# A change to a kernel

A Trainium2 kernel in Tile for eight cores. Each change is traced through the code before it is run; then its result is given, and at the end why.

## The inputs

From the reference program:

~~~python
D_MODEL = 1024
BATCH = 1
SEQ = 1024
DEPTH = 2
N_MIXERS = 2
N_GLA = (DEPTH + 1) // 2
N_DIFF = DEPTH // 2
GLA_HEADS = 4
GLA_DK = D_MODEL // 2
GLA_DV = D_MODEL
GLA_HK = GLA_DK // GLA_HEADS
GLA_HV = GLA_DV // GLA_HEADS
GLA_GATE_RANK = 16
GLA_TAU = 16.0
GLA_CHUNK = 64
DIFF_HEADS = 8
DIFF_HEAD_DIM = D_MODEL // (2 * DIFF_HEADS)
Q_BLOCK = 128
D_FF = -(-8 * D_MODEL // (3 * 256)) * 256
NORM_EPS = 1e-6
SUBLN_EPS = 1e-5
kernel_name = "hybrid_gla_diffattn_swiglu"
_drawn_inputs = setup_float32
def setup_float32(seed: int = 0) -> dict:
    key = jax.random.key(0)
    ks = jax.random.split(key, 20)
    D = D_MODEL
    def w(k, shape, fan_in):
        return jax.random.normal(k, shape, jnp.float32) * fan_in ** -0.5
    def gain(k, shape):
        return 1.0 + 0.02 * jax.random.normal(k, shape, jnp.float32)
    gla_in_w = 2 * GLA_DK + 2 * GLA_DV
    return {
        "x": jax.random.normal(ks[0], (BATCH, SEQ, D), jnp.float32),
        "gla_w_in": w(ks[1], (N_GLA, D, gla_in_w), D),
        "gla_w_gate_a": w(ks[2], (N_GLA, D, GLA_GATE_RANK), D),
        "gla_w_gate_b": w(ks[3], (N_GLA, GLA_GATE_RANK, GLA_DK), GLA_GATE_RANK),
        "gla_b_gate": 0.1 * jax.random.normal(ks[4], (N_GLA, GLA_DK), jnp.float32),
        "gla_norm": gain(ks[5], (N_GLA, GLA_HV)),
        "gla_w_out": w(ks[6], (N_GLA, GLA_DV, D), GLA_DV),
        "diff_w_in": w(ks[7], (N_DIFF, D, 3 * D), D),
        "diff_lam_q1": 0.1 * jax.random.normal(ks[8], (N_DIFF, DIFF_HEAD_DIM), jnp.float32),
        "diff_lam_k1": 0.1 * jax.random.normal(ks[9], (N_DIFF, DIFF_HEAD_DIM), jnp.float32),
        "diff_lam_q2": 0.1 * jax.random.normal(ks[10], (N_DIFF, DIFF_HEAD_DIM), jnp.float32),
        "diff_lam_k2": 0.1 * jax.random.normal(ks[11], (N_DIFF, DIFF_HEAD_DIM), jnp.float32),
        "diff_norm": gain(ks[12], (N_DIFF, 2 * DIFF_HEAD_DIM)),
        "diff_w_out": w(ks[13], (N_DIFF, D, D), D),
        "norm_mixer": gain(ks[14], (DEPTH, D)),
        "norm_ffn": gain(ks[15], (DEPTH, D)),
        "ffn_w_in": w(ks[16], (DEPTH, D, 2 * D_FF), D),
        "ffn_w_out": w(ks[17], (DEPTH, D_FF, D), D_FF),
        "norm_final": gain(ks[18], (D,)),
    }
def setup_float32(seed=0):
    import zlib
    import numpy as np
    out = dict(_drawn_inputs(seed))
    spreads = {}
    factors = {'gla_norm': 3.797,
     'diff_lam_k1': 8.0,
     'diff_lam_q2': 8.0,
     'diff_norm': 6.419,
     'norm_ffn': 2.761,
     'norm_final': 2.902}
    for name, (base, spread) in spreads.items():
        noise = np.random.default_rng([zlib.crc32(name.encode()), seed]).standard_normal(out[name].shape)
        drawn = base * np.exp(spread * noise) if base else spread * noise
        out[name] = __import__('jax').numpy.asarray(drawn.astype(out[name].dtype))
    for name, factor in factors.items():
        out[name] = (out[name] * factor).astype(out[name].dtype)
    return out
def setup_inputs():
    return {k: jnp.asarray(v).astype(jnp.bfloat16) for k, v in setup_float32(0).items()}
~~~

## The kernel

This version passes the check below.

~~~python
import math
import ml_dtypes
import numpy as np
from concourse import bass, mybir
from concourse.libnrt import ArmIdentity
from concourse.replica_groups import get_dma_mask_from_physical
BF = mybir.dt.bfloat16
F32 = mybir.dt.float32
ACT = mybir.ActivationFunctionType
ALU = mybir.AluOpType
AX = mybir.AxisListType
GROUPS = [list(range(8))]
LAMBDA_INIT = 0.8 - 0.6 * math.exp(-0.3)
F0 = 256
F1 = 96
def input_shard_spec():
    return {"x": (None, ("core_a", "core_b", "hbm"), None)}
def kernel(tc, ins, outs):
    nc = tc.nc
    out = outs[0]
    pid = nc.sync.partition_id()
    from contextlib import ExitStack
    with ExitStack() as ctx:
        cpool = ctx.enter_context(tc.sbuf_pool(name="consts", bufs=1))
        wpool = ctx.enter_context(tc.sbuf_pool(name="weights", bufs=1))
        apool = ctx.enter_context(tc.sbuf_pool(name="acts", bufs=1))
        ptp = ctx.enter_context(tc.psum_pool(name="ptp", bufs=1))
        ctx.enter_context(tc.manual_schedule(
                engines={mybir.EngineType.Pool, mybir.EngineType.PE, mybir.EngineType.DVE, mybir.EngineType.Activation}
            ))
        pstack = ctx.enter_context(ExitStack())
        mm = {}
        def psum_layout(**bufs):
            pstack.close()
            for nme, n in bufs.items():
                mm[nme] = pstack.enter_context(tc.psum_pool(name=f"ps_{nme}", bufs=n, reuse_waits="tile"))
        def bank(dt=F32, shape=None):
            return mm["bank"].tile(shape or [128, 512], dt, name="bank", tag="bank")
        psum_layout(bank=7)
        wsrc = cpool.tile([128, 512], BF, name="wsrc")
        nc.vector.memset(wsrc[:], 0.5)
        def warm(n):
            ps = bank()
            for i in range(n):
                nc.tensor.matmul(ps[:], lhsT=wsrc[:, 0:128], rhs=wsrc[:], start=(i == 0), stop=(i == n - 1))
        warm(7)
        eye = np.eye(128, dtype=np.float32)
        tri_ki = np.triu(np.ones((128, 128), np.float32))
        neg_qk = np.where(np.tril(np.ones((128, 128))) > 0, 0.0, -1e30).astype(np.float32)
        cstb_np = np.concatenate([eye, neg_qk, neg_qk.T, tri_ki], axis=1).astype(ml_dtypes.bfloat16)
        cstb_d = nc.inline_tensor(np.ascontiguousarray(cstb_np))
        cst_d = nc.inline_tensor(np.ascontiguousarray(eye))
        cstb = cpool.tile([128, 512], BF, name="cstb")
        nc.scalar.dma_start(out=cstb[:], in_=cstb_d[:, :])
        cst = cpool.tile([128, 128], F32, name="cst")
        ident_f = cst[:, 0:128]
        ident = cstb[:, 0:128]
        negqk = cstb[:, 128:256]
        negkq = cstb[:, 256:384]
        tri = cstb[:, 384:512]
        def sync_load(out, in_, gate=None):
            ld = nc.sync.dma_start(out=out, in_=in_)
            if gate is not None:
                tc.add_manual_dep(
                    ld.ins,
                    gate.ins.name,
                    mybir.DependencyInfo(mybir.DependencyClass.Sync, mybir.DependencyReason.DATA),
                    reason="weights queue behind the exchange",
                )
            return ld
        xraw = cpool.tile([128, 1024], BF, name="xraw")
        nc.sync.dma_start(out=xraw[:], in_=ins["x"][0])
        NM = 16
        vrow = cpool.tile([NM, 128], BF, name="vrow")
        nc.scalar.dma_start(out=vrow[:], in_=ins["norm_mixer"].rearrange("a (k p) -> (a k) p", p=128))
        NV = 20
        vrow2 = cpool.tile([NV, 128], BF, name="vrow2")
        head = pid // 2
        gw = ins["gla_w_in"][0].rearrange("(k p) c -> p k c", p=128)
        wvz = wpool.tile([128, 8, 144], BF, name="wvz")
        nc.sync.dma_start(out=wvz[:, :, 0:128], in_=gw[:, :, bass.ds(pid * 128 + 1024, 128)])
        nc.scalar.dma_start(
            out=wvz[:, :, 128:144],
            in_=ins["gla_w_gate_a"][0].rearrange("(k p) c -> p k c", p=128),
        )
        nc.scalar.dma_start(out=vrow2[0:16, :], in_=ins["norm_ffn"].rearrange("a (k p) -> (a k) p", p=128))
        nc.scalar.dma_start(out=vrow2[16:17, :], in_=ins["diff_norm"][:, :])
        nc.scalar.dma_start(out=vrow2[17:19, :], in_=ins["gla_norm"].rearrange("a (k p) -> (a k) p", p=128))
        nc.scalar.dma_start(out=cst[:], in_=cst_d[:, :])
        nc.sync.dma_start(out=vrow2[19:20, :], in_=ins["gla_b_gate"][:, bass.ds(head * 128, 128)])
        wb = wpool.tile([16, 128], BF, name="wb")
        nc.sync.dma_start(out=wb[:], in_=ins["gla_w_gate_b"][0][:, bass.ds(head * 128, 128)])
        wq = wpool.tile([128, 8, 128], BF, name="wq")
        wk = wpool.tile([128, 8, 128], BF, name="wk")
        wr = wpool.tile([128, 8, 128], BF, name="wr")
        wo_gla = wpool.tile([128, 8, 1024], BF, name="wo_gla", tag="womix")
        dw = ins["diff_w_in"][0].rearrange("(k p) c -> p k c", p=128)
        wdq = wpool.tile([128, 8, 128], BF, name="wdq")
        wdk = wpool.tile([128, 8, 128], BF, name="wdk")
        wdv = wpool.tile([128, 8, 128], BF, name="wdv")
        lam_in = cpool.tile([128, 4, 64], BF, name="lam_in")
        gfin = cpool.tile([128, 1024], BF, name="gfin")
        def load_ffn_in(layer, gate):
            w = ins["ffn_w_in"][layer].rearrange("(k p) c -> p k c", p=128)
            w0 = wpool.tile([128, 8, 2, F0], BF, name=f"fin0_{layer}", tag="fin0")
            w1 = wpool.tile([128, 8, 2, F1], BF, name=f"fin1_{layer}", tag="fin1")
            for u in range(2):
                sync_load(w0[:, :, u, :], w[:, :, bass.ds(pid * 352 + u * 2816, F0)], gate)
            for u in range(2):
                sync_load(w1[:, :, u, :], w[:, :, bass.ds(pid * 352 + u * 2816 + F0, F1)], gate)
            return w0, w1
        def load_ffn_out(layer, t, parts, gate):
            w = ins["ffn_w_out"][layer]
            for r in parts:
                if r < 8:
                    sync_load(
                        t[:, 2 * r : 2 * r + 2, :],
                        w[r * 352 : r * 352 + F0, :].rearrange("(t p) c -> p t c", p=128),
                        gate,
                    )
                    continue
                k = r - 8
                p = 0
                while p < 128:
                    flat = k * 128 + p
                    rr, c = divmod(flat, F1)
                    n = min(F1 - c, 128 - p)
                    row = rr * 352 + F0 + c
                    sync_load(t[p : p + n, 16 + k, :], w[row : row + n, :], gate)
                    p += n
        ones_f = cpool.tile([128, 128], F32, name="ones_f")
        nc.vector.memset(ones_f[:], 1.0)
        mhalf = cpool.tile([128, 8], F32, name="mhalf")
        nc.vector.memset(mhalf[:], -0.5)
        vcol = cpool.tile([128, NM + NV], F32, name="vcol")
        vps = ptp.tile([128, NM], BF, name="vps", tag="tp")
        nc.tensor.transpose(vps[:], vrow[:], ident[0:NM, 0:NM])
        nc.vector.tensor_copy(vcol[:, 0:NM], vps[:])
        dnorm = cpool.tile([128, 1], F32, name="dnorm")
        nbg = cpool.tile([128, 1], F32, name="nbg")
        def more_vectors():
            vps = ptp.tile([128, NV], BF, name="vps2", tag="tp")
            nc.tensor.transpose(vps[:], vrow2[:], ident[0:NV, 0:NV])
            nc.vector.tensor_copy(vcol[:, NM : NM + NV], vps[:])
            nc.vector.tensor_scalar(dnorm[:], vcol[:, 32:33], 1.0 - LAMBDA_INIT, None, ALU.mult)
            nc.vector.tensor_scalar(nbg[:], vcol[:, 35:36], -1.0, None, ALU.mult)
        def rsqrt(out_ap, in_ap, n, eps):
            nc.gpsimd.tensor_scalar(out_ap, in_ap, 1.0 / n, eps, ALU.mult, ALU.add)
            nc.gpsimd.tensor_tensor(out_ap, out_ap, mhalf[:, 0 : out_ap.shape[-1]], ALU.pow)
        class Gather:
            pass
        def norm_gather(idx, pieces, produce, finish, gcol, with_rows, mid=None):
            g = Gather()
            starts = [sum(pieces[:i]) for i in range(len(pieces))]
            where = {k0 + j: (i, j) for i, k0 in enumerate(starts) for j in range(pieces[i])}
            np_ = len(pieces)
            ss = apool.tile([128, np_], F32, name=f"ss{idx}", tag="ss")
            junk = apool.tile([128, 512], BF, name=f"sqj{idx}", tag="sqj")
            xt = apool.tile([128, 8 * 8 * 128], BF, name=f"xt{idx}", tag="xt")
            dests = [
                xt[:, k0 * 1024 : (k0 + n) * 1024].rearrange("p (r k t) -> p r k t", r=8, k=n)
                for k0, n in zip(starts, pieces)
            ]
            npay = 129 if with_rows else 1
            pay = apool.tile([128, npay], F32, name=f"pay{idx}", tag="pay")
            pall = apool.tile([128, 8, npay], F32, name=f"pall{idx}", tag="pall")
            with tc.collective(
                replica_groups=GROUPS, shared_outs=[xt[:], pall[:]], sems=np_ + 1
            ) as cc:
                produce(0, 0)
                produce(0, 1)
                for h, (k0, n) in enumerate(zip(starts, pieces)):
                    if h + 1 < np_:
                        produce(h + 1, 0)
                    xb, after = finish(h)
                    tp = ptp.tile([128, n, 128], BF, name=f"tp{idx}_{h}", tag="tp")
                    for kk in range(n):
                        nc.tensor.transpose(tp[:, kk, :], xb[:, kk * 128 : kk * 128 + 128], ident)
                    if h + 1 < np_:
                        produce(h + 1, 1)
                    nc.scalar.activation(junk[:, 0 : n * 128], xb, ACT.Square, accum_out=ss[:, h : h + 1])
                    mine = apool.tile([128, n, 128], BF, name=f"mine{idx}_{h}", tag=f"mine{h}")
                    c = gcol + k0
                    nc.vector.tensor_tensor(
                        mine[:],
                        tp[:],
                        vcol[:, c : c + n].rearrange("p (n o) -> p n o", o=1).broadcast_to([128, n, 128]),
                        ALU.mult,
                    )
                    inc = cc.remote_dma_broadcast_einops(
                        dests[h].rearrange("p r k t -> p r (k t)"),
                        mine[:].rearrange("p k t -> p (k t)"),
                        remote_sem=cc.sems[h],
                        repeat="R p f -> S p R f",
                    )
                    cc.wait_inc(cc.sems[h], inc, acquire=[dests[h]])
                    after()
                g.piece_trigger = cc.last_trigger
                g.ks = [list(range(k0, k0 + n)) for k0, n in zip(starts, pieces)]
                g.tok = lambda k, t: dests[where[k][0]][:, t, where[k][1], :]
                g.mov = lambda k, hh: dests[where[k][0]][:, 4 * hh : 4 * hh + 4, where[k][1], :]
                if idx == 0:
                    warm(7)
                if mid is not None:
                    mid(g)
                tot = apool.tile([128, 1], F32, name=f"tot{idx}", tag="tot")
                nc.vector.reduce_sum(tot[:], ss[:], axis=AX.X)
                rcol = pay[:, npay - 1 : npay]
                rsqrt(rcol, tot[:], 1024, 1e-6)
                if with_rows:
                    diag = apool.tile([128, 128], F32, name=f"diag{idx}", tag="diag")
                    nc.vector.tensor_scalar(diag[:], ident_f, rcol, None, ALU.mult)
                    rp = ptp.tile([128, 128], F32, name=f"rp{idx}", tag="tp")
                    nc.tensor.matmul(rp[:], lhsT=ones_f[:], rhs=diag[:], start=True, stop=True)
                    nc.vector.tensor_copy(pay[:, 0:128], rp[:])
                inc = cc.remote_dma_broadcast_einops(
                    pall[:], pay[:], remote_sem=cc.sems[np_], repeat="R p f -> S p R f"
                )
                cc.wait_inc(cc.sems[np_], inc, acquire=[pall[:]])
            g.trigger = cc.last_trigger
            g.pall = pall
            g.rcol = lambda t: pall[:, t, npay - 1 : npay]
            g.rows = lambda a, b: pall[:, a:b, 0:128]
            return g
        gstack = ExitStack()
        gpool = gstack.enter_context(tc.sbuf_pool(name="gla", bufs=1))
        vzp = [bank(shape=[128, 3, 144]) for _ in range(3)]
        def vz_part(h0, piece):
            for t in range(8):
                for k in h0.ks[piece]:
                    nc.tensor.matmul(
                        vzp[t // 3][:, t % 3, :],
                        lhsT=h0.tok(k, t),
                        rhs=wvz[:, k, :],
                        start=(k == 0 and t % 3 == 0),
                        stop=(k == 7 and t in (2, 5, 7)),
                    )
        rmask = gpool.tile([128, 8, 128], BF, name="rmask")
        Ko = gpool.tile([128, 8, 128], BF, name="Ko")
        A = gpool.tile([128, 8, 128], BF, name="A")
        h0 = norm_gather(
            0,
            [4, 4],
            lambda h, part: None,
            lambda h: (xraw[:, 512 * h : 512 * h + 512], lambda: None),
            0,
            True,
        )
        nc.gpsimd.memset(rmask[:], 1.0)
        nc.gpsimd.memset(rmask[:, :, 0:1], 0.0)
        nc.gpsimd.memset(Ko[:, :, 64:128], 0.0)
        nc.gpsimd.memset(A[:, :, 0:64], 0.0)
        sync_load(wk[:], gw[:, :, bass.ds(head * 128 + 512, 128)], h0.piece_trigger)
        sync_load(wq[:], gw[:, :, bass.ds(head * 128, 128)], h0.piece_trigger)
        sync_load(wr[:], gw[:, :, bass.ds(pid * 128 + 2048, 128)], h0.piece_trigger)
        for j in range(2):
            sync_load(
                wo_gla[:, 4 * j : 4 * j + 4, :],
                ins["gla_w_out"][0][j * 512 : j * 512 + 512, :].rearrange("(k p) c -> p k c", p=128),
                h0.trigger,
            )
        fin = load_ffn_in(0, h0.trigger)
        fout = wpool.tile([128, 22, 1024], BF, name="fout_0", tag="fout")
        load_ffn_out(0, fout, range(0, 3), h0.trigger)
        def fview(t):
            return t[:].rearrange("p c l -> p (c l)")
        def pair(t, c0):
            return t[:, c0 : c0 + 4, :]
        S16 = 1.0 / 16.0
        BIG = 1e38
        vz = gpool.tile([128, 8, 144], BF, name="vz")
        zT = gpool.tile([16, 1024], BF, name="zT")
        u = gpool.tile([128, 8, 128], F32, name="u", tag="g1")
        C = gpool.tile([128, 8, 128], F32, name="C", tag="g3")
        qs = gpool.tile([128, 8, 128], BF, name="qs")
        ks = gpool.tile([128, 8, 128], BF, name="ks")
        sr = gpool.tile([128, 8, 128], BF, name="sr")
        def project(w, hh):
            ps = bank()
            for k in range(8):
                nc.tensor.matmul(ps[:], lhsT=w[:, k, :], rhs=h0.mov(k, hh), start=(k == 0), stop=(k == 7))
            return ps
        def scaled(dst, ps, hh, scalar):
            nc.vector.scalar_tensor_tensor(
                dst[:, 4 * hh : 4 * hh + 4, :],
                ps[:].rearrange("p (c l) -> p c l", l=128),
                scalar,
                h0.rows(4 * hh, 4 * hh + 4),
                ALU.mult,
                ALU.mult,
            )
        vz_part(h0, 0)
        more_vectors()
        vz_part(h0, 1)
        for t in range(8):
            nc.scalar.activation(vz[:, t, :], vzp[t // 3][:, t % 3, :], ACT.Copy, scale=h0.rcol(t))
        kp = project(wk, 0)
        zps = ptp.tile([16, 8, 128], BF, name="zps", tag="tp")
        for t in range(8):
            nc.tensor.transpose(zps[:, t, :], vz[:, t, 128:144], ident)
        nc.vector.tensor_copy(zT[:], zps[:].rearrange("p a b -> p (a b)"))
        scaled(ks, kp, 0, 1.0)
        kp = project(wk, 1)
        ups = []
        for hh in range(2):
            ps = bank()
            nc.tensor.matmul(ps[:], lhsT=wb[:], rhs=zT[:, hh * 512 : hh * 512 + 512], start=True, stop=True)
            nc.scalar.activation(
                fview(u)[:, hh * 512 : hh * 512 + 512], ps[:], ACT.Softplus, scale=-1.0, bias=nbg[:]
            )
        scaled(ks, kp, 1, 1.0)
        for hh in range(2):
            hs = slice(hh * 512, hh * 512 + 512)
            nc.vector.tensor_tensor_scan(
                fview(C)[:, hs], fview(rmask)[:, hs], fview(u)[:, hs], 0.0, ALU.mult, ALU.add
            )
            if hh == 0:
                scaled(qs, project(wq, 0), 0, 128**-0.5)
        C4 = C[:].rearrange("p c (b l) -> p c b l", b=2)
        dE = gpool.tile([128, 8, 128], F32, name="dE", tag="g1")
        nc.gpsimd.tensor_tensor(dE[:], C[:], C[:, :, 127:128].broadcast_to([128, 8, 128]), ALU.subtract)
        Do = gpool.tile([128, 8, 64], F32, name="Do")
        nc.gpsimd.tensor_tensor(
            Do[:], C4[:, :, 0, :], C4[:, :, 1, 31:32].broadcast_to([128, 8, 64]), ALU.subtract
        )
        D = gpool.tile([128, 8, 2, 64], F32, name="D", tag="g2")
        for b in range(2):
            nc.vector.tensor_tensor(
                D[:, :, b, :], C4[:, :, b, :], C4[:, :, b, 31:32].broadcast_to([128, 8, 64]), ALU.subtract
            )
        scaled(qs, project(wq, 1), 1, 128**-0.5)
        Eq = gpool.tile([128, 8, 128], BF, name="Eq")
        nc.scalar.activation(fview(Eq), fview(C), ACT.Exp, scale=-S16)
        Dv = D[:].rearrange("p c b l -> p (c b l)")
        Ed = gpool.tile([128, 8, 128], BF, name="Ed")
        nc.scalar.activation(fview(Ed), Dv, ACT.Exp, scale=-S16)
        Ekd = gpool.tile([128, 8, 128], BF, name="Ekd")
        nc.scalar.activation(fview(Ekd), Dv, ACT.Exp, scale=S16)
        Ek = gpool.tile([128, 8, 128], BF, name="Ek")
        nc.scalar.activation(fview(Ek), fview(dE), ACT.Exp, scale=S16)
        Eo = gpool.tile([128, 8, 64], BF, name="Eo")
        nc.scalar.activation(Eo[:], Do[:], ACT.Exp, scale=S16)
        dec = gpool.tile([128, 8, 1], F32, name="dec")
        nc.scalar.activation(dec[:], C[:, :, 127:128], ACT.Exp, scale=-S16)
        Qe = gpool.tile([128, 8, 128], BF, name="Qe")
        nc.gpsimd.tensor_tensor(fview(Qe), fview(Eq), fview(qs), ALU.mult)
        Qd = gpool.tile([128, 8, 128], BF, name="Qd")
        nc.vector.scalar_tensor_tensor(fview(Qd), fview(Ed), BIG, fview(qs), ALU.min, ALU.mult)
        Kd = gpool.tile([128, 8, 128], BF, name="Kd")
        nc.vector.scalar_tensor_tensor(fview(Kd), fview(Ekd), BIG, fview(ks), ALU.min, ALU.mult)
        Ke = gpool.tile([128, 8, 128], BF, name="Ke")
        nc.vector.tensor_tensor(fview(Ke), fview(Ek), fview(ks), ALU.mult)
        nc.vector.tensor_tensor(Ko[:, :, 0:64], Eo[:], ks[:, :, 0:64], ALU.mult)
        rps = []
        for c0 in range(0, 8, 4):
            ps = bank(shape=[128, 4, 128])
            for j in range(4):
                for k in range(8):
                    nc.tensor.matmul(
                        ps[:, j, :], lhsT=h0.tok(k, c0 + j), rhs=wr[:, k, :], start=(k == 0), stop=(k == 7)
                    )
            rps.append(ps)
        pds, pos = [], []
        for c0 in range(0, 8, 4):
            pd = bank(shape=[128, 4, 128])
            for j in range(4):
                c = c0 + j
                nc.tensor.matmul(pd[:, j, :], lhsT=Kd[:, c, :], rhs=Qd[:, c, :], start=True, stop=True)
            pds.append(pd)
        ktp = ptp.tile([128, 8, 128], BF, name="ktp", tag="tp")
        for c in range(7):
            nc.tensor.transpose(ktp[:, c, :], Ke[:, c, :], ident)
        KeT = gpool.tile([128, 8, 128], BF, name="KeT")
        nc.scalar.activation(KeT[:, 0:7, :], ktp[:, 0:7, :], ACT.Copy)
        for n, c0 in enumerate(range(0, 8, 4)):
            for b in range(2):
                sl = slice(64 * b, 64 * b + 64)
                nc.vector.tensor_tensor(
                    A[sl, c0 : c0 + 4, sl],
                    pds[n][sl, :, sl],
                    tri[sl, sl].rearrange("p (o l) -> p o l", o=1).broadcast_to([64, 4, 64]),
                    ALU.mult,
                )
        for c0 in range(0, 8, 4):
            po = bank(shape=[128, 4, 64])
            for j in range(4):
                c = c0 + j
                nc.tensor.matmul(po[:, j, :], lhsT=Ko[:, c, :], rhs=Qd[:, c, 64:128], start=True, stop=True)
            nc.scalar.activation(A[0:64, c0 : c0 + 4, 64:128], po[0:64, :, :], ACT.Copy)
        S = gpool.tile([128, 8, 128], F32, name="S", tag="g1")
        Sb = gpool.tile([128, 8, 128], BF, name="Sb")
        for c0 in range(0, 7, 4):
            kv = bank(shape=[128, 4, 128])
            for j in range(min(4, 7 - c0)):
                c = c0 + j
                nc.tensor.matmul(kv[:, j, :], lhsT=KeT[:, c, :], rhs=vz[:, c, 0:128], start=True, stop=True)
            for j in range(min(4, 7 - c0)):
                c = c0 + j
                if c == 0:
                    nc.vector.tensor_copy(S[:, 1, :], kv[:, j, :])
                else:
                    nc.vector.scalar_tensor_tensor(
                        S[:, c + 1, :], S[:, c, :], dec[:, c, :], kv[:, j, :], ALU.mult, ALU.add
                    )
                nc.gpsimd.tensor_copy(Sb[:, c + 1, :], S[:, c + 1, :])
        for n, c0 in enumerate(range(0, 8, 4)):
            for j in range(4):
                nc.scalar.activation(sr[:, c0 + j, :], rps[n][:, j, :], ACT.Silu, scale=h0.rcol(c0 + j))
        og = gpool.tile([128, 8, 128], BF, name="og")
        sq = gpool.tile([128, 128], BF, name="sq")
        ssg = gpool.tile([128, 8, 1], F32, name="ssg")
        for c0 in range(0, 8, 4):
            po = bank(shape=[128, 4, 128])
            for j in range(4):
                c = c0 + j
                nc.tensor.matmul(po[:, j, :], lhsT=A[:, c, :], rhs=vz[:, c, 0:128], start=True, stop=(c == 0))
                if c:
                    nc.tensor.matmul(po[:, j, :], lhsT=Qe[:, c, :], rhs=Sb[:, c, :], start=False, stop=True)
            nc.vector.tensor_tensor(pair(og, c0), po[:], pair(sr, c0), ALU.mult)
            for j in range(4):
                nc.scalar.activation(sq[:], po[:, j, :], ACT.Square, accum_out=ssg[:, c0 + j, :])
        warm(18)
        oTm = apool.tile([128, 8, 128], BF, name="oTm", tag="oT")
        ssr = apool.tile([128, 8, 1], F32, name="ssr")
        with tc.collective(replica_groups=GROUPS, shared_outs=[oTm[:], ssr[:]], sems=2) as cc:
            inc = cc.remote_dma_broadcast_einops(
                oTm[:], og[:], remote_sem=cc.sems[0], rearrange="R p S f -> S p R f"
            )
            inc2 = cc.remote_dma_broadcast_einops(
                ssr[:], ssg[:], remote_sem=cc.sems[1], rearrange="R p S f -> S p R f"
            )
            cc.wait_inc(cc.sems[0], inc, acquire=[oTm[:]])
            cc.wait_inc(cc.sems[1], inc2, acquire=[ssr[:]])
        gstack.close()
        load_ffn_out(0, fout, range(3, 5), cc.last_trigger)
        rh = apool.tile([128, 4], F32, name="rh")
        nc.vector.tensor_tensor(rh[:], ssr[:, 0::2, 0], ssr[:, 1::2, 0], ALU.add)
        rsqrt(rh[:], rh[:], 256, 1e-6)
        dg = apool.tile([128, 4, 128], BF, name="dg")
        for hd in range(4):
            nc.vector.tensor_scalar(dg[:, hd, :], ident, rh[:, hd : hd + 1], None, ALU.mult)
        oT = [apool.tile([128, 4, 128], BF, name=f"oTg{j}") for j in range(2)]
        for j in range(2):
            ps = bank(shape=[128, 4, 128])
            for hd in range(4):
                nc.tensor.matmul(ps[:, hd, :], lhsT=oTm[:, 2 * hd + j, :], rhs=dg[:, hd, :], start=True, stop=True)
            if j == 0:
                nc.vector.tensor_scalar(oT[j][:], ps[:], vcol[:, 33 + j : 34 + j], None, ALU.mult)
            else:
                nc.scalar.activation(oT[j][:], ps[:], ACT.Copy, scale=vcol[:, 33 + j : 34 + j])
        x = cpool.tile([128, 1024], F32, name="xres")
        PC = [2, 2, 2, 2]
        PW = [256 * p for p in range(4)]
        xb = apool.tile([128, 1024], BF, name="xb")
        class Out:
            def __init__(self, prev):
                self.prev = prev
                self.acc = {}
            def bank(self, p):
                if p not in self.acc:
                    self.acc[p] = bank(shape=[128, 256])
                return self.acc[p]
            def finish(self, p, want_b=True):
                sl = slice(PW[p], PW[p] + 256)
                def after():
                    nc.vector.tensor_tensor(x[:, sl], self.acc[p][:], self.prev[:, sl], ALU.add)
                if want_b:
                    nc.vector.tensor_tensor(xb[:, sl], self.acc[p][:], self.prev[:, sl], ALU.add)
                return xb[:, sl], after
        class GlaOut(Out):
            def produce(self, p, part):
                for r in range(4 * part, 4 * part + 4):
                    nc.tensor.matmul(
                        self.bank(p)[:],
                        lhsT=oT[r % 2][:, r // 2, :],
                        rhs=wo_gla[:, r, PW[p] : PW[p] + 256],
                        start=(r == 0),
                        stop=(r == 7),
                    )
        def ffn(layer, hg, fin, fout, extra):
            w0, w1 = fin
            hid = [
                apool.tile([128, 8, F0], BF, name=f"hid0_{layer}", tag="hid0"),
                apool.tile([128, 8, F1], BF, name=f"hid1_{layer}", tag="hid1"),
            ]
            rec = [
                apool.tile([128, 8, F0], BF, name=f"rec0_{layer}", tag="rec0"),
                apool.tile([128, 8, F1], BF, name=f"rec1_{layer}", tag="rec1"),
            ]
            hT = {}
            flats = [rec[0][:].rearrange("p r f -> p (r f)"), rec[1][:].rearrange("p r f -> p (r f)")]
            def turn(gi):
                t0, t1 = ((0, 8), (8, 16), (16, 19), (19, 22))[gi]
                n = t1 - t0
                tp = bank(BF, shape=[128, 8, 128])
                dst = apool.tile([128, n, 128], BF, name=f"hT{layer}_{gi}", tag=f"hT{gi}")
                for j in range(n):
                    t = t0 + j
                    src = flats[0][:, t * 128 : t * 128 + 128] if t < 16 else flats[1][:, (t - 16) * 128 : (t - 15) * 128]
                    nc.tensor.transpose(tp[:, j, :], src, ident)
                    hT[t] = dst[:, j, :]
                if gi % 2 == 0:
                    nc.vector.tensor_copy(dst[:], tp[:, 0:n, :])
                else:
                    nc.scalar.activation(dst[:], tp[:, 0:n, :], ACT.Copy)
            for g, (w, F) in enumerate(((w0, F0), (w1, F1))):
                for ts in (range(5), range(5, 8)):
                    pss = {}
                    for ks_ in hg.ks:
                        for t in ts:
                            if ks_[0] == 0:
                                pss[t] = bank(shape=[128, 2, F])
                            for k in ks_:
                                nc.tensor.matmul(
                                    pss[t][:], lhsT=hg.tok(k, t), rhs=w[:, k], start=(k == 0), stop=(k == 7)
                                )
                    for t in ts:
                        sg = apool.tile([128, F], BF, name=f"sg{layer}_{g}_{t}", tag=f"sg{g}", bufs=3)
                        nc.scalar.activation(sg[:], pss[t][:, 0, :], ACT.Silu, scale=hg.rcol(t))
                        nc.vector.scalar_tensor_tensor(
                            hid[g][:, t, :], pss[t][:, 1, :], hg.rcol(t), sg[:], ALU.mult, ALU.mult
                        )
                    if g == 0 and ts[0] == 0:
                        extra()
                    if g == 1 and ts[0] == 0:
                        turn(0)
                        turn(1)
                with tc.collective(replica_groups=GROUPS, shared_outs=[rec[g][:]], sems=1) as cc:
                    inc = cc.remote_dma_broadcast_einops(
                        rec[g][:], hid[g][:], remote_sem=cc.sems[0], rearrange="R p S f -> S p R f"
                    )
                    cc.wait_inc(cc.sems[0], inc, acquire=[rec[g][:]])
            class FfnOut(Out):
                def mms(self, p, ts):
                    for t in ts:
                        nc.tensor.matmul(
                            self.bank(p)[:],
                            lhsT=hT[t],
                            rhs=fout[:, t, PW[p] : PW[p] + 256],
                            start=(t == 0),
                            stop=(t == 21),
                        )
                def produce(self, p, part):
                    if p == 0 and part == 0:
                        self.mms(0, range(16))
                        self.mms(1, range(16))
                        turn(2)
                        turn(3)
                    lo = 16 if p < 2 else 0
                    if p > 0:
                        self.mms(p, range(lo, lo + 4) if part == 0 else range(lo + 4, 22))
                    elif part == 0:
                        self.mms(p, range(lo, 22))
            return FfnOut(x)
        go = GlaOut(xraw)
        h1 = norm_gather(1, PC, go.produce, go.finish, 16, False)
        dstack = ExitStack()
        dpool = dstack.enter_context(tc.sbuf_pool(name="diff", bufs=1, reuse_waits="tile"))
        qa = [dpool.tile([128, 1024], BF, name=f"qa{a}") for a in range(2)]
        ka = [dpool.tile([128, 1024], BF, name=f"ka{a}") for a in range(2)]
        MROW = (64, 0)
        vx = dpool.tile([128, 8, 129], BF, name="vx")
        mxp = [dpool.tile([128, 8, 128], BF, name=f"mxp{a}") for a in range(2)]
        def clear():
            for a in range(2):
                lo = slice(64, 128) if a == 0 else slice(0, 64)
                nc.vector.memset(qa[a][lo, :], 0.0)
                nc.vector.memset(ka[a][lo, :], 0.0)
                nc.vector.memset(ka[a][MROW[a] : MROW[a] + 1, :], -1.0)
                nc.vector.memset(mxp[a][:], 0.0)
            nc.vector.memset(vx[:, :, 128:129], 1.0)
        load_ffn_out(0, fout, range(5, 14), h1.trigger)
        sync_load(wdq[:], dw[:, :, bass.ds(pid * 128, 128)], h1.trigger)
        sync_load(wdk[:], dw[:, :, bass.ds(pid * 128 + 1024, 128)], h1.trigger)
        sync_load(wdv[:], dw[:, :, bass.ds(pid * 128 + 2048, 128)], h1.trigger)
        for i, nme in enumerate(["diff_lam_q1", "diff_lam_k1", "diff_lam_q2", "diff_lam_k2"]):
            sync_load(lam_in[:, i, :], ins[nme][:, :].broadcast_to([128, 64]), h1.trigger)
        sync_load(gfin[:], ins["norm_final"].rearrange("(o d) -> o d", o=1).broadcast_to([128, 1024]), h1.trigger)
        ff = ffn(0, h1, fin, fout, clear)
        tok4 = lambda ap: ap.rearrange("p (c l) -> p c l", l=128)
        kb = [bank() for _ in range(2)]
        qb = [bank() for _ in range(2)]
        def qk_part(h, piece):
            for w, bs, hh in ((wdk, kb, 0), (wdq, qb, 0), (wdk, kb, 1), (wdq, qb, 1)):
                for k in h.ks[piece]:
                    nc.tensor.matmul(bs[hh][:], lhsT=w[:, k, :], rhs=h.mov(k, hh), start=(k == 0), stop=(k == 7))
        def attn_mid(h):
            for piece in range(2):
                qk_part(h, piece)
        h2 = norm_gather(2, PC, ff.produce, ff.finish, 8, True, attn_mid)
        qk_part(h2, 2)
        qk_part(h2, 3)
        wo_diff = wpool.tile([128, 8, 1024], BF, name="wo_diff", tag="womix")
        for j in range(2):
            sync_load(
                wo_diff[:, 4 * j : 4 * j + 4, :],
                ins["diff_w_out"][0][j * 512 : j * 512 + 512, :].rearrange("(k p) c -> p k c", p=128),
                h2.trigger,
            )
        fin = load_ffn_in(1, h2.trigger)
        fout = wpool.tile([128, 22, 1024], BF, name="fout_1", tag="fout")
        load_ffn_out(1, fout, range(14), h2.trigger)
        lprod = cpool.tile([128, 2, 64], F32, name="lprod")
        nc.vector.tensor_tensor(lprod[:], lam_in[:, 0::2, :], lam_in[:, 1::2, :], ALU.mult)
        lsum = cpool.tile([128, 2], F32, name="lsum")
        nc.vector.reduce_sum(lsum[:], lprod[:], axis=AX.X)
        lexp = cpool.tile([128, 2], F32, name="lexp")
        nc.scalar.activation(lexp[:], lsum[:], ACT.Exp)
        neglam = cpool.tile([128, 1], F32, name="neglam")
        nc.vector.tensor_scalar(
            neglam[:], lexp[:, 1:2], lexp[:, 0:1], LAMBDA_INIT, ALU.subtract, ALU.subtract
        )
        def evac(hh):
            for dst, bs in ((ka, kb), (qa, qb)):
                for a in range(2):
                    pr = slice(64 * a, 64 * a + 64)
                    nc.vector.tensor_tensor(
                        tok4(dst[a][pr, hh * 512 : hh * 512 + 512]),
                        tok4(bs[hh][pr, :]),
                        h2.pall[pr, 4 * hh : 4 * hh + 4, 0:128],
                        ALU.mult,
                    )
        def best(i, a):
            ps = mm["wide"].tile([128, 8, 128], F32, name="wide", tag="wide")
            flat = ps[:].rearrange("p a b -> p (a b)")
            w = (i + 1) * 128
            for c0 in range(0, w, 512):
                c1 = min(w, c0 + 512)
                nc.tensor.matmul(
                    flat[:, c0:c1],
                    lhsT=qa[a][:, i * 128 : i * 128 + 128],
                    rhs=ka[a][:, c0:c1],
                    start=True,
                    stop=(c1 < w),
                )
            nc.tensor.matmul(ps[:, i, :], lhsT=ident, rhs=negqk, start=False, stop=True)
            nc.vector.reduce_max(mxp[a][:, i, MROW[a] : MROW[a] + 1], flat[:, 0:w], axis=AX.X)
        def rows(i):
            ps = ptp.tile([128, 2, 128], F32, name="mrow", tag="tp")
            for a in range(2):
                nc.tensor.matmul(ps[:, a, :], lhsT=mxp[a][:, i, :], rhs=ident, start=True, stop=True)
            for a in range(2):
                mr = MROW[a]
                nc.scalar.activation(qa[a][mr : mr + 1, i * 128 : i * 128 + 128], ps[mr : mr + 1, a, :], ACT.Copy)
        PT = [dpool.tile([128, 36 * 128], BF, name=f"PT{a}") for a in range(2)]
        offs = [i * (i + 1) // 2 * 128 for i in range(8)]
        def probs(i):
            for a in range(2):
                for j0 in range(0, i + 1, 4):
                    j1 = min(i + 1, j0 + 4)
                    ps = bank(shape=[128, 4, 128])
                    for j in range(j0, j1):
                        nc.tensor.matmul(
                            ps[:, j - j0, :],
                            lhsT=ka[a][:, j * 128 : j * 128 + 128],
                            rhs=qa[a][:, i * 128 : i * 128 + 128],
                            start=True,
                            stop=(j < i),
                        )
                    if j1 == i + 1:
                        nc.tensor.matmul(ps[:, i - j0, :], lhsT=ident, rhs=negkq, start=False, stop=True)
                    o = offs[i] + j0 * 128
                    w = (j1 - j0) * 128
                    nc.scalar.activation(
                        PT[a][:, o : o + w], ps[:, 0 : j1 - j0, :].rearrange("p a b -> p (a b)"), ACT.Exp, scale=0.125
                    )
        od = dpool.tile([128, 8, 128], F32, name="od")
        ORDER = [1, 3, 5, 7, 6, 4, 2, 0]
        GRP = ((0, 4), (4, 7), (7, 8))
        ssd = [dpool.tile([128, b - a], F32, name=f"ssd{a}") for a, b in GRP]
        rsd = dpool.tile([128, 8, 2], F32, name="rsd")
        odT = dpool.tile([128, 8, 128], BF, name="odT")
        sqd = dpool.tile([128, 128], F32, name="sqd")
        pos = {}
        def ssq(n):
            g = 0 if n < 4 else 1 if n < 7 else 2
            return ssd[g][:, n - GRP[g][0] : n - GRP[g][0] + 1]
        def values(n):
            i = ORDER[n]
            po = bank(shape=[128, 2, 129])
            for a in range(2):
                for j in range(i + 1):
                    o = offs[i] + j * 128
                    nc.tensor.matmul(
                        po[:, a, :], lhsT=PT[a][:, o : o + 128], rhs=vx[:, j, :], start=(j == 0), stop=(j == i)
                    )
            pos[n] = dpool.tile([128, 2, 129], F32, name=f"pos{n}", tag="pos", bufs=3)
            nc.scalar.activation(pos[n][:], po[:], ACT.Copy)
        def weigh(n):
            nc.vector.reciprocal(rsd[:, n, :], pos[n][:, :, 128])
            o1 = dpool.tile([128, 128], F32, name=f"o1_{n}", tag="o1", bufs=2)
            nc.gpsimd.tensor_scalar(o1[:], pos[n][:, 1, 0:128], rsd[:, n, 1:2], neglam[:], ALU.mult, ALU.mult)
            return o1
        def combine(n, o1):
            nc.vector.scalar_tensor_tensor(
                od[:, n, :], pos[n][:, 0, 0:128], rsd[:, n, 0:1], o1[:], ALU.mult, ALU.add
            )
            nc.vector.scalar_tensor_tensor(
                sqd[:], od[:, n, :], 1.0, od[:, n, :], ALU.mult, ALU.mult, accum_out=ssq(n)
            )
        def subroot(g):
            rsqrt(ssd[g][:], ssd[g][:], 128, 1e-5)
        def subnorm(g):
            lo, hi = GRP[g]
            idx = sorted(range(lo, hi), key=lambda n: ORDER[n])
            otp = ptp.tile([128, 4, 128], BF, name="otp", tag="tp")
            for m, n in enumerate(idx):
                ob = dpool.tile([128, 128], BF, name=f"ob{n}", tag="ob", bufs=3)
                nc.vector.tensor_scalar(ob[:], od[:, n, :], ssq(n), None, ALU.mult)
                nc.tensor.transpose(otp[:, m, :], ob[:], ident)
            b0, b1 = ORDER[idx[0]], ORDER[idx[-1]]
            nc.scalar.activation(odT[:, b0 : b1 + 1 : 2, :], otp[:, 0 : hi - lo, :], ACT.Copy, scale=dnorm[:])
        def project_v(c0):
            ps = bank(shape=[128, 4, 128])
            for j in range(4):
                for k in range(8):
                    nc.tensor.matmul(
                        ps[:, j, :], lhsT=h2.tok(k, c0 + j), rhs=wdv[:, k, :], start=(k == 0), stop=(k == 7)
                    )
            for j in range(4):
                nc.scalar.activation(vx[:, c0 + j, 0:128], ps[:, j, :], ACT.Copy, scale=h2.rcol(c0 + j))
        project_v(0)
        project_v(4)
        evac(0)
        evac(1)
        psum_layout(bank=3, wide=2)
        o1s = {}
        for n in range(13):
            if n < 8:
                best(ORDER[n], 0)
            if 2 <= n < 10:
                probs(ORDER[n - 2])
            if n < 8:
                best(ORDER[n], 1)
            if 1 <= n < 9:
                rows(ORDER[n - 1])
            if 3 <= n < 11:
                values(n - 3)
            if 4 <= n < 12:
                o1s[n - 4] = weigh(n - 4)
            if n >= 5:
                combine(n - 5, o1s.pop(n - 5))
            if n == 8:
                subroot(0)
            if n == 10:
                subnorm(0)
            if n == 11:
                subroot(1)
        subroot(2)
        subnorm(1)
        warm(4)
        subnorm(2)
        psum_layout(bank=7)
        warm(8)
        oT2 = apool.tile([128, 8, 128], BF, name="oT2", tag="oT")
        with tc.collective(replica_groups=GROUPS, shared_outs=[oT2[:]], sems=1) as cc:
            inc = cc.remote_dma_broadcast_einops(
                oT2[:], odT[:], remote_sem=cc.sems[0], rearrange="R p S f -> S p R f"
            )
            cc.wait_inc(cc.sems[0], inc, acquire=[oT2[:]])
        dstack.close()
        class DiffOut(Out):
            def produce(self, p, part):
                for r in range(4 * part, 4 * part + 4):
                    nc.tensor.matmul(
                        self.bank(p)[:],
                        lhsT=oT2[:, r, :],
                        rhs=wo_diff[:, r, PW[p] : PW[p] + 256],
                        start=(r == 0),
                        stop=(r == 7),
                    )
        do = DiffOut(x)
        h3 = norm_gather(3, PC, do.produce, do.finish, 24, False)
        ff = ffn(1, h3, fin, fout, lambda: None)
        fss = apool.tile([128, 4], F32, name="fss")
        fj = apool.tile([128, 512], BF, name="fj", tag="sqj")
        ypool = ctx.enter_context(tc.sbuf_pool(name="y", bufs=1, reuse_waits="tile"))
        xg = ypool.tile([128, 1024], F32, name="xg")
        y = [ypool.tile([128, 512], BF, name=f"y{h}") for h in range(2)]
        yall = [ypool.tile([128, 8, 512], BF, name=f"yall{h}") for h in range(2)]
        with tc.collective(replica_groups=GROUPS, shared_outs=[yall[0][:], yall[1][:]], sems=2) as cc:
            ff.produce(0, 0)
            for p in range(4):
                if p < 3:
                    ff.produce(p + 1, 0)
                    ff.produce(p + 1, 1)
                ff.finish(p, False)[1]()
                sl = slice(PW[p], PW[p] + 256)
                nc.scalar.activation(fj[:, 0:256], x[:, sl], ACT.Square, accum_out=fss[:, p : p + 1])
                nc.vector.tensor_tensor(xg[:, sl], x[:, sl], gfin[:, sl], ALU.mult)
            ftot = apool.tile([128, 1], F32, name="ftot")
            nc.vector.reduce_sum(ftot[:], fss[:], axis=AX.X)
            rsqrt(ftot[:], ftot[:], 1024, 1e-6)
            nc.vector.tensor_scalar(y[0][:], xg[:, 0:512], ftot[:], None, ALU.mult)
            nc.scalar.activation(y[1][:], xg[:, 512:1024], ACT.Copy, scale=ftot[:])
            phys = {a.logical: a.pa for a in (ArmIdentity(k, n=128) for k in range(128))}
            for arm in tc.SwitchCoreId(engines=[mybir.EngineType.Pool], n=128):
                rank = arm.logical % 8
                base = arm.logical - rank
                to = phys[base]
                for h in range(2):
                    cc.remote_dma(
                        yall[h][:, rank, :],
                        y[h][:],
                        remote_sem=cc.sems[h],
                        pid=to.pnc,
                        routing_id=arm.pa.rid,
                        dma_engine_mask=get_dma_mask_from_physical(arm.pa.phys, to.phys),
                    )
                if rank == 0:
                    for h in range(2):
                        inc = sum(
                            get_dma_mask_from_physical(phys[base + r].phys, to.phys).bit_count() for r in range(8)
                        )
                        cc.wait_inc(cc.sems[h], inc, acquire=[yall[h][:]])
        ov = out[0].rearrange("(r p) f -> p r f", p=128)
        with tc.If(pid == 0):
            for h in range(2):
                nc.sync.dma_start(out=ov[:, :, 512 * h : 512 * h + 512], in_=yall[h][:])
~~~

## The check

Each version is built for the chip and then run in the instruction-level simulator with its race detector on. The run must end, and the outputs must be finite and agree with the reference within bounds. A version can fail by a data race, a semaphore race, a deadlock, NaN or inf, wrong values, a read of memory that it has not written, or a refusal by the build. The simulator fills memory that was never written with NaN and refuses most reads of bytes that still belong to an earlier tile. Tile gives a tile its slot at its first write; tiles of one tag take their slots in the order in which the code first writes them, while other ready work may be reordered; a deadlock over slots is found when the kernel is built.

## Change 1, to the kernel above

~~~diff
--- before.py
+++ after.py
@@ -644,36 +644,33 @@
                 nc.scalar.activation(qa[a][mr : mr + 1, i * 128 : i * 128 + 128], ps[mr : mr + 1, a, :], ACT.Copy)
         PT = [dpool.tile([128, 36 * 128], BF, name=f"PT{a}") for a in range(2)]
         offs = [i * (i + 1) // 2 * 128 for i in range(8)]
-        def probs(i):
-            for a in range(2):
-                for j0 in range(0, i + 1, 4):
-                    j1 = min(i + 1, j0 + 4)
-                    ps = bank(shape=[128, 4, 128])
-                    for j in range(j0, j1):
-                        nc.tensor.matmul(
-                            ps[:, j - j0, :],
-                            lhsT=ka[a][:, j * 128 : j * 128 + 128],
-                            rhs=qa[a][:, i * 128 : i * 128 + 128],
-                            start=True,
-                            stop=(j < i),
-                        )
-                    if j1 == i + 1:
-                        nc.tensor.matmul(ps[:, i - j0, :], lhsT=ident, rhs=negkq, start=False, stop=True)
-                    o = offs[i] + j0 * 128
-                    w = (j1 - j0) * 128
-                    nc.scalar.activation(
-                        PT[a][:, o : o + w], ps[:, 0 : j1 - j0, :].rearrange("p a b -> p (a b)"), ACT.Exp, scale=0.125
-                    )
+        def prob(i, a, j0):
+            j1 = min(i + 1, j0 + 4)
+            ps = bank(shape=[128, 4, 128])
+            for j in range(j0, j1):
+                nc.tensor.matmul(
+                    ps[:, j - j0, :],
+                    lhsT=ka[a][:, j * 128 : j * 128 + 128],
+                    rhs=qa[a][:, i * 128 : i * 128 + 128],
+                    start=True,
+                    stop=(j < i),
+                )
+            if j1 == i + 1:
+                nc.tensor.matmul(ps[:, i - j0, :], lhsT=ident, rhs=negkq, start=False, stop=True)
+            o = offs[i] + j0 * 128
+            w = (j1 - j0) * 128
+            nc.scalar.activation(
+                PT[a][:, o : o + w], ps[:, 0 : j1 - j0, :].rearrange("p a b -> p (a b)"), ACT.Exp, scale=0.125
+            )
         od = dpool.tile([128, 8, 128], F32, name="od")
         ORDER = [1, 3, 5, 7, 6, 4, 2, 0]
-        GRP = ((0, 4), (4, 7), (7, 8))
+        GRP = ((0, 4), (4, 8))
         ssd = [dpool.tile([128, b - a], F32, name=f"ssd{a}") for a, b in GRP]
         rsd = dpool.tile([128, 8, 2], F32, name="rsd")
         odT = dpool.tile([128, 8, 128], BF, name="odT")
-        sqd = dpool.tile([128, 128], F32, name="sqd")
         pos = {}
         def ssq(n):
-            g = 0 if n < 4 else 1 if n < 7 else 2
+            g = n // 4
             return ssd[g][:, n - GRP[g][0] : n - GRP[g][0] + 1]
         def values(n):
             i = ORDER[n]
@@ -684,17 +681,24 @@
                     nc.tensor.matmul(
                         po[:, a, :], lhsT=PT[a][:, o : o + 128], rhs=vx[:, j, :], start=(j == 0), stop=(j == i)
                     )
-            pos[n] = dpool.tile([128, 2, 129], F32, name=f"pos{n}", tag="pos", bufs=3)
-            nc.scalar.activation(pos[n][:], po[:], ACT.Copy)
+            if n < 5:
+                pos[n] = dpool.tile([128, 2, 129], F32, name=f"pos{n}", tag="pos", bufs=3)
+                nc.scalar.activation(pos[n][:], po[:], ACT.Copy)
+            else:
+                pos[n] = po
+        def recip(n):
+            nc.vector.reciprocal(rsd[:, n, :], pos[n][:, :, 128])
         def weigh(n):
-            nc.vector.reciprocal(rsd[:, n, :], pos[n][:, :, 128])
-            o1 = dpool.tile([128, 128], F32, name=f"o1_{n}", tag="o1", bufs=2)
-            nc.gpsimd.tensor_scalar(o1[:], pos[n][:, 1, 0:128], rsd[:, n, 1:2], neglam[:], ALU.mult, ALU.mult)
+            o1 = dpool.tile([128, 128], F32, name=f"o1_{n}", tag="o1", bufs=3)
+            eng = nc.gpsimd if n < 5 else nc.vector
+            eng.tensor_scalar(o1[:], pos[n][:, 1, 0:128], rsd[:, n, 1:2], neglam[:], ALU.mult, ALU.mult)
             return o1
         def combine(n, o1):
             nc.vector.scalar_tensor_tensor(
                 od[:, n, :], pos[n][:, 0, 0:128], rsd[:, n, 0:1], o1[:], ALU.mult, ALU.add
             )
+        def square(n):
+            sqd = dpool.tile([128, 128], F32, name=f"sqd{n}", tag="sqd", bufs=2)
             nc.vector.scalar_tensor_tensor(
                 sqd[:], od[:, n, :], 1.0, od[:, n, :], ALU.mult, ALU.mult, accum_out=ssq(n)
             )
@@ -725,31 +729,47 @@
         evac(1)
         psum_layout(bank=3, wide=2)
         o1s = {}
-        for n in range(13):
+        for n in range(10):
+            work = []
+            if 3 <= n:
+                work.append(lambda: values(n - 3))
+            if n < 8:
+                work.append(lambda: best(ORDER[n], 1))
+            if 1 <= n < 9:
+                work.append(lambda: rows(ORDER[n - 1]))
             if n < 8:
                 best(ORDER[n], 0)
-            if 2 <= n < 10:
-                probs(ORDER[n - 2])
-            if n < 8:
-                best(ORDER[n], 1)
-            if 1 <= n < 9:
-                rows(ORDER[n - 1])
-            if 3 <= n < 11:
-                values(n - 3)
-            if 4 <= n < 12:
+            if n >= 2:
+                i = ORDER[n - 2]
+                tiles = [(a, j0) for a in range(2) for j0 in range(0, i + 1, 4)]
+                for m, (a, j0) in enumerate(tiles):
+                    prob(i, a, j0)
+                    if m and work:
+                        work.pop()()
+            while work:
+                work.pop()()
+            if n == 9:
+                subroot(0)
+            if n >= 4:
+                recip(n - 4)
                 o1s[n - 4] = weigh(n - 4)
             if n >= 5:
                 combine(n - 5, o1s.pop(n - 5))
-            if n == 8:
-                subroot(0)
-            if n == 10:
-                subnorm(0)
-            if n == 11:
-                subroot(1)
-        subroot(2)
+                square(n - 5)
+        values(7)
+        combine(5, o1s.pop(5))
+        for n in (6, 7):
+            recip(n)
+        square(5)
+        o1s = {n: weigh(n) for n in (6, 7)}
+        for n in (6, 7):
+            combine(n, o1s[n])
+        for n in (6, 7):
+            square(n)
+        subroot(1)
+        subnorm(0)
+        warm(3)
         subnorm(1)
-        warm(4)
-        subnorm(2)
         psum_layout(bank=7)
         warm(8)
         oT2 = apool.tile([128, 8, 128], BF, name="oT2", tag="oT")
~~~

### Trace

**Step 1. The hunks.**
- Hunk 1: `probs(i)` becomes `prob(i, a, j0)`, one `bank` tile per call. `GRP` goes from three groups to two, `ssd` to two [128, 4] tiles, `ssq` uses `n // 4`, and the single `sqd` tile goes.
- Hunk 2: `values(n)` keeps its `po` PSUM tile as `pos[n]` for n >= 5. The reciprocal leaves `weigh` as `recip`. `o1` gets three slots, and `weigh` moves to VectorE for n >= 5. `combine` is split, with `square` allocating `sqd{n}`, tag `sqd`, bufs=2.
- Hunk 3: the loop has ten trips, with a `work` list of lambdas popped between `prob` calls, then a hand-written tail. `subnorm(0)` moves after the loop, `subnorm(2)` goes, and `warm(4)` becomes `warm(3)`.

**Step 2. `prob` against `probs`.** The body is the old inner body. `tiles = [(a, j0) for a in range(2) for j0 in range(0, i + 1, 4)]` yields the old pairs: i=1 gives (0,0),(1,0); i=7 gives (0,0),(0,4),(1,0),(1,4); i=0 gives (0,0),(1,0). All of `PT` block i is still written.

**Step 3. Do the lambdas see the right n?** They read `n` late, but `while work: work.pop()()` drains the list before the trip ends, so `n` still has this trip's value. The comprehension's `a` and `j0` are its own, and `prob` takes arguments. Nothing stale.

**Step 4. Order of the popped work.** `pop()` takes the end: `rows`, then `best(..., 1)`, then `values`.
- Trip 0: `best(1,0)`, `best(1,1)`.
- Trip 1: `best(3,0)`, `rows(1)`, `best(3,1)`. `rows(1)` reads `mxp` columns that trip 0 wrote for both a.
- Trip 2: `best(5,0)`, `prob(1,0,0)`, `prob(1,1,0)`, `rows(3)`, `best(5,1)`. The `prob` calls read the `qa` row that `rows(1)` wrote in trip 1.
- Trip 5 (i=7): `best(4,0)`, `prob(7,0,0)`, `prob(7,0,4)`, `rows(6)`, `prob(7,1,0)`, `best(4,1)`, `prob(7,1,4)`, `values(2)`. `values(2)` is i=5, whose `PT` blocks came in trip 4.
- Trip 8: `prob(2,...)` twice, `rows(0)`, `values(5)`.
- Trip 9: `prob(0,...)` twice, `values(6)`. Then `values(7)` reads i=0, written in trip 9.

Could `rows` spoil a later `best`? It writes only columns `i * 128 : i * 128 + 128` of block ORDER[n-1], while `best(ORDER[n], 1)` reads block ORDER[n] of `qa`, whose `MROW` row is still zero. The blocks are disjoint.

**Step 5. Which n gets each statistic step?** Trips 4..9 run `recip` and `weigh` for 0..5. Trips 5..9 run `combine` and `square` for 0..4. The tail does `combine(5)` and `square(5)`, and `recip`, `weigh`, `combine`, `square` for 6 and 7. Each of 0..7 occurs once. `o1s.pop(5)` finds the entry stored in trip 9.

`subroot(0)` in trip 9 needs squares 0..3, and `square(3)` ran in trip 8. `subroot(1)` follows `square(7)`, so all four columns of `ssd[1]` are written. `mhalf[:, 0:4]` is inside its eight columns. The closing line is `for n in (6, 7): square(n)` ahead of `subroot(1)`.

**Step 6. `subnorm(1)` with four members.** n = 4..7 have ORDER 6,4,2,0; sorted they are n = 7,6,5,4, so b0=0, b1=6, and `odT[:, 0:7:2, :]` has four entries, matching `otp[:, 0:4, :]`. Group 0 gives 1:8:2, also four. `odT` is covered fully. `otp` was already [128, 4, 128], in the `tp` slot that `rows` used. `ob` with three slots cycles behind its transposes; the fourth waits for the first, which does not depend on it.

**Step 7. Are the PSUM operands legal?** For n >= 5, `recip` reads PSUM on VectorE with one tensor input. `weigh` picks `eng = nc.gpsimd if n < 5 else nc.vector`, and GpSimd may not touch PSUM; the threshold equals that of `if n < 5:` in `values`, so GpSimd only sees SBUF copies. `combine` takes PSUM as in0 and the SBUF `o1` as in1. The Trainium skill's PSUM page allows a VectorE instruction one PSUM tensor input; that is met. `rsd` and `neglam` are both F32 pointer scalars, so they share a dtype. All operands start at partition 0.

**Step 8. Can the held PSUM tiles lock up three bank slots?** The layout is 3 + 2×2 + 1 = 8 banks. The allocations at the end run P8a, P8b, V5, P9a, P9b, V6, V7, then `warm(3)`.

Under rotation V6 gets V5's slot. V5's last reader is `combine(5)`, which is written after `values(6)` and `values(7)`. Is there a cycle? VectorE up to `combine(5)`: `recip(5)`, `weigh(5)`, `combine(4)`, `square(4)`, `combine(5)`. These need V5 (already computed), `pos4` and `o1_4`. `weigh(4)` sits on GpSimd in trip 8, before `subroot(0)`, which needs only `square(3)`. None of it needs V6 or V7, so TensorE waits at V6 and is released.

V7 takes P9a's slot, freed by its Exp. If slots are taken as they fall free, V5, V6 and V7 fit the three anyway. `warm(3)` has no reader and takes a slot freed by P9b's Exp, or by V5. Under rotation the wait graph stays acyclic because the tail places `combine(5, o1s.pop(5))` ahead of `recip(6)`.

**Step 9. The SBUF tags.** `pos` with three slots: `values(3)` in trip 6 needs `pos0`, whose last reader `combine(0)` is in trip 5; `values(4)` in trip 7 needs `pos1`, read by `combine(1)` in trip 6. Every release precedes its request. `o1` with three slots: at `weigh(7)` the live tiles are `o1_6` and `o1_7`, as `combine(5)` is already past. `sqd` is written and never read, two slots, VectorE only.

**Step 10. Bank sharing and accumulation.** In `values` the a=1 start clears bits after the a=0 group has finished, and nothing accumulates into a=0 again. VectorE reads V5 while TensorE writes other tiles; each `bank` tile fills one bank alone, and Tile orders accesses within a tile. All 2×129 columns are written, so column 128 exists for `recip`.

**Step 11. Space.** `o1` and `sqd` grow by 512 bytes each per partition. Consts near 13 KiB, weights 88, acts 50 and diff 45 leave about ten KiB under 208, so 1 KiB fits.

**Step 12. The close of the pools.** `psum_layout(bank=7)` comes after `subnorm(1)`, and all readers of V5..V7 precede it. The pools have `reuse_waits="tile"`, so each later tile waits only for the users of earlier tiles on its own bank. `dstack.close()` still follows the exchange of `odT`.

**Step 13. Weighing.** No fault was found. The riskiest new access is VectorE reading `po` of `values(5)` in PSUM while TensorE may want that slot for `values(6)`. It closes on `combine(5, o1s.pop(5))`, which depends on nothing from V6 or V7. The arithmetic is unchanged apart from order and engine. The forecast is a pass, with slot handling by the builder as the remaining doubt.

Verdict before the run: it passes the check (chance of passing: 88 in 100).

### Result

The version passed the check.

## Why change 1 passed

A near version read memory that it had not written, or went out of bounds:

~~~text
concourse.bass_interp.WorkerFailure: Worker process crashed during simulation: 1 (exit code 1), 2 (exit code 1), 3 (exit code 1), 4 (exit code 1), 5 (exit code 1), 6 (exit code 1), 7 (exit code 1), 8 (exit code 1)
Worker 1 raised RuntimeError: Attempt to read data for sbuf tensor ssd0_1223 (id: 140) accessed memory that's potentially conflicting with
- Ekd_390 (line 337, id: 55)
(The other workers' errors are in this exception's `raised`, and on stderr.)
~~~

From that version to this one:

~~~diff
--- before.py
+++ after.py
@@ -749,5 +749,5 @@
             while work:
                 work.pop()()
-            if n == 8:
+            if n == 9:
                 subroot(0)
             if n >= 4:
~~~

The place where the near version broke was the root of the first group. `subroot(0)` runs `rsqrt` over all four columns of `ssd[0]`, which the `accum_out=ssq(n)` of squares 0 to 3 fill. In the passing kernel `if n == 8` stood after `combine(n - 5, o1s.pop(n - 5))`, and that `combine` held the square, so column 3 was written first. The change moves the root ahead of `recip`, `combine` and `square` in the trip. In trip 8 `square(n - 5)` is `square(3)`, so a root at its head comes one square too early. `if n == 9:` puts it after that square.

The near version differs only in `n == 8`. There columns 0 to 2 were written and column 3 was not, so the read met bytes still credited to an earlier tile: the message names `ssd0_1223` and `Ekd_390`. It does not print the column or the instruction; column 3 and the GpSimd read in `rsqrt` follow from the code. The deciding rule is the checker's refusal of a read of bytes that belong to an earlier tile.

On a chip (not run) such a root would take leftover bytes, and `square(3)` would then overwrite column 3 with an unrooted sum.

The retained `po` of `values(5)` is released by `combine(5, o1s.pop(5))`, which needs neither `values(6)` nor `values(7)`; those of `values(6)` and `values(7)` are released by their own `combine` in the tail.

The trace in hindsight. Step 5 decided it: "`square(3)` ran in trip 8", one trip before the root. Its quoted closing line covers only `subroot(1)`; for `subroot(0)` the line is `if n == 9:`, and Step 13 ranks another access as riskiest.

Step 8 is false in "which needs only `square(3)`": `subroot(0)` reads four columns and needs squares 0 to 3, as Step 5 says. Step 11 is false in "weights 88": the tiles sum to 87,552 bytes, 85.5 KiB. Its "about ten KiB" left is also off: its own figures leave 12, and the tile sizes near 15.

Step 8's "If slots are taken as they fall free" was a guess about the builder. The pass settles that this build found no slot deadlock and enough space.

To carry over. When an in-place root over a tile of accumulated columns moves ahead of the accumulation in a software-pipelined loop, recount which trip writes its last column and shift the trigger by that trip.
